# A change to a kernel

A Trainium2 kernel in raw Bass. Each change is traced through the code before it is run; then its result is given, and at the end why.

## The inputs

From the reference program:

~~~python
D_MODEL = 1024
BATCH = 1
SEQ = 512
DEPTH = 2
DEC_BATCH = 1
DEC_SEQ = 64
PAST_LEN = 128
CHUNK = 64
N_PAR_LAYERS = (DEPTH + 1) // 2
N_GM_LAYERS = DEPTH // 2
POOL_WINDOWS = (2, 4, 8, 16)
POOL_GROUPS = 4
POOL_GROUP_DIM = D_MODEL // 8
POOL_WIDTH = POOL_GROUPS * POOL_GROUP_DIM
POOL_STATE = max(POOL_WINDOWS) - 1
N_HEADS = 8
HEAD_DIM = D_MODEL // 16
N_KV_HEADS = 4
Q_PER_KV = N_HEADS // N_KV_HEADS
ATT_WIDTH = N_HEADS * HEAD_DIM
N_IDX_HEADS = 8
IDX_DIM = 64
TOPK_MAX = 256
Q_BLOCK = 128
ROPE_THETA = 500000.0
MIX_WIDTH = POOL_WIDTH + ATT_WIDTH
GM_CHUNK = 128
GM_HALF = D_MODEL
GM_GROUPS = 8
GM_GROUP_DIM = GM_HALF // GM_GROUPS
N_EXPERT_GROUPS = 4
EXPERTS_PER_GROUP = 8
N_EXPERTS = N_EXPERT_GROUPS * EXPERTS_PER_GROUP
TOPK_IN_GROUP = 2
D_EXPERT = D_MODEL // 4
MOE_BLOCK = 128
RMS_EPS = 1e-6
LN_EPS = 1e-5
kernel_name = "hybrid_pool_dsa_gmlp_hmoe_stream_step"
~~~

The reference program's inputs, by name, type and shape:

~~~text
x_prompt: float32 [1, 512, 1024]
x_sample: float32 [1, 64, 1024]
cache_k: float32 [1, 1, 128, 4, 64]
cache_v: float32 [1, 1, 128, 4, 64]
cache_idx_k: float32 [1, 1, 128, 64]
state_pool: float32 [1, 1, 15, 512]
norm_mix: float32 [2, 1024]
norm_ffn: float32 [2, 1024]
norm_final: float32 [1024]
par_w_in: float32 [1, 1024, 2120]
par_pool_w: float32 [1, 4, 128, 128]
par_pool_scale: float32 [1, 512]
par_w_out: float32 [1, 1024, 1024]
gm_w_in: float32 [1, 1024, 2048]
gm_ln_g: float32 [1, 1024]
gm_ln_b: float32 [1, 1024]
gm_ws: float32 [1, 8, 128, 128]
gm_bs: float32 [1, 8, 128]
gm_w_out: float32 [1, 1024, 1024]
moe_router_group: float32 [2, 1024, 4]
moe_router_expert: float32 [2, 1024, 32]
moe_w_gate: float32 [2, 32, 1024, 256]
moe_w_up: float32 [2, 32, 1024, 256]
moe_w_down: float32 [2, 32, 256, 1024]
~~~

## The kernel

This version passes the check below. Parts that the changes do not touch are left out, as marked.

~~~python
from contextlib import ExitStack
import numpy as np
import concourse.bass as bass
from concourse import mybir
F32 = mybir.dt.float32
F32R = mybir.dt.float32r
BF16 = mybir.dt.bfloat16
I32 = mybir.dt.int32
U32 = mybir.dt.uint32
ALU = mybir.AluOpType
ACT = mybir.ActivationFunctionType
AX = mybir.AxisListType
P = 128
D = 1024
C = D // P
TP, TS = 512, 64
T = TP + TS
PAST = 128
ROWS = [P] * (TP // P) + [TS]
T0 = [P * j for j in range(len(ROWS))]
NT = len(ROWS)
PW_ = 512
NG = 4
HIST = 15
NH, NKV, HD = 8, 4, 64
NIH = 8
QKV = 1608
QC = QKV // 4
OQ, OK_, OV, OQI, OKI, OWI = 0, 512, 768, 1024, 1536, 1600
NE, EG, NGRP = 32, 8, 4
FE = 256
BLK = 64
# ... lines 33 to 39 stand in the diff
NEG_SEL = -3.4e38
NEG = -1.0e30
LINE = HIST + TP + HIST + TS
XP0, XS0 = HIST, HIST + TP + HIST
HALF = T // 2
SCALE = HD ** -0.5
CON = {}
# ... lines 47 to 53 left out
def constants():
    con = np.zeros((P, NCON), np.float32)
    def put(name, a):
        lo, hi = CON[name]
# ... lines 58 to 81 left out
def build(nc, a, out):
    es = ExitStack()
    with es:
        sb = lambda name, shape, dt=F32: es.enter_context(nc.sbuf_tensor(name, shape, dt))
        sem = lambda name: es.enter_context(nc.semaphore(name))
        ps = [es.enter_context(nc.psum_tensor(f"bank{i}", [P, 512], F32)) for i in range(8)]
# ... lines 88 to 93 left out
        hT = sb("hT", [P, C, T])
        ring_at = place()
        ring = sb("ring", [P, 24576])
        mid = sb("mid", [P, 7168])
        dw_at = place()
        dw = sb("dw", [P, 2, C, 512])
# ... lines 100 to 103 left out
        pscale = sb("pscale", [P, NG])
# ... lines 105 to 107 left out
        cell = sb("cell", [1, 6])
        tab = sb("tab", [P, NPB, 2], I32)
        m8 = sb("m8", [P, 8])
        gates = sb("gates", [P, NT, 2])
        gix = sb("gix", [P, 2, 2], I32)
        six = sb("six", [P, 2, 2], I32)
        ovf = sb("ovf", [P, NOV + 2], I32)
        def c_(name, n=None):
            lo, hi = CON[name]
# ... lines 117 to 128 left out
        pool_out = rl.rearrange("p a n -> p (a n)").rearrange("p (a n) -> p a n", a=2)
        sm = cut(ring, 1024).rearrange("p (a n) -> p a n", a=2)
        pr = cut(ring, 1024).rearrange("p (a n) -> p a n", a=2)
        pT = cut(ring, 1024).rearrange("p (a n) -> p a n", a=2)
        kdc = pT.rearrange("p a n -> p (a n)")[:, 0:640].rearrange("p (a n) -> p a n", a=5)
        kd = cut(ring, 1024).rearrange("p (b a n) -> p b a n", b=2, a=4)
        at[0] = 8192
        R = cut(ring, NT * QKV).rearrange("p (j n) -> p j n", j=NT)
# ... lines 137 to 141 left out
        kic = cut(ring, 64)
# ... lines 143 to 148 left out
        wsr = ring[:, 20480:21504].rearrange("p (g n) -> p g n", g=8)
# ... lines 150 to 154 left out
        ckr = mid[:, 2048:2304]
        dT = mid[:, 0:4 * T].rearrange("p (g t) -> p g t", g=NG)
        line = mid[:, 2304:2304 + NG * LINE].rearrange("p (g t) -> p g t", g=NG)
# ... lines 158 to 211 left out
        s_con, s_small, s_xl = sem("con_loaded"), sem("small_loaded"), [sem(f"x_loaded{j}") for j in range(NT)]
        s_cache, s_gain, s_wr = sem("cache_loaded"), sem("gain_loaded"), sem("router_loaded")
        s_dw, s_dwf = [sem(f"dense_loaded{b}") for b in range(2)], sem("dense_used")
        s_pwl, s_gml = sem("pool_w_loaded"), sem("gmlp_small_loaded")
        s_ssq, s_h, s_tp, s_ht = sem("squares"), sem("rows_normed"), sem("rows_turned"), sem("hT_written")
# ... lines 217 to 220 left out
        s_res = sem("residual_added")
        s_pps, s_pev = sem("proj_done"), sem("proj_copied")
        s_dup, s_rope, s_tt, s_te = sem("keys_doubled"), sem("roped"), sem("heads_turned"), sem("heads_copied")
        s_is, s_ie, s_ia, s_mb = sem("index_scores"), sem("index_relu"), sem("index_added"), sem("mask_made")
        s_m0, s_pz = sem("mask0_made"), sem("line_zeroed")
        s_s, s_sm, s_nm, s_ex = sem("scores"), sem("scores_masked"), sem("neg_max"), sem("exp_done")
        s_pr, s_ptp, s_pte = sem("probs"), sem("probs_turned"), sem("probsT_copied")
        s_pv, s_oe = sem("pv_done"), sem("heads_out")
        s_pc, s_dt, s_yp, s_ype = sem("pool_chain"), sem("pool_diff"), sem("pool_y"), sem("pool_y_copied")
        s_pot, s_poe = sem("pool_state_turned"), sem("pool_state_copied")
# ... lines 231 to 237 left out
        s_wst, s_wsm, s_gps, s_gev = sem("ws_turned"), sem("ws_masked"), sem("gm_in_done"), sem("gelu_done")
# ... lines 239 to 243 left out
        s_xg = [[sem(f"gathered{l}{b}") for b in range(2)] for l in L2]
        s_sc = [[sem(f"scattered{l}{b}") for b in range(2)] for l in L2]
# ... lines 246 to 250 left out
        s_cry, o_cry = ([sem(f"{n}{l}") for l in L2] for n in ("carried", "ov_carried"))
        o_wgu, o_wd, o_xg, o_t, o_te, o_gu = ([sem(f"ov_{n}{l}") for l in L2] for n in
                                              ("gate_up_loaded", "down_loaded", "gathered", "turned", "xT", "gate_up"))
# ... lines 254 to 269 stand in the diff
        @block.sync
        def _(sp):
            def dense(q):
                if q >= 2:
                    sp.wait_ge(s_dwf, q - 1)
                if q < 4:
                    lo = PW_ + order(q)
                    src = a["par_w_in"][0, :, lo:lo + QC].rearrange("(p c) n -> p c n", c=C)
                elif q == 4:
                    src = a["par_w_in"][0, :, 0:PW_].rearrange("(p c) n -> p c n", c=C)
                elif q < 7:
                    src = a["par_w_out"][0, :, (q - 5) * 512:(q - 4) * 512].rearrange("(c p) n -> p c n", c=C)
                elif q < 11:
                    lo = [1024, 1536, 0, 512][q - 7]
                    src = a["gm_w_in"][0, :, lo:lo + 512].rearrange("(p c) n -> p c n", c=C)
                else:
                    src = a["gm_w_out"][0, :, (q - 11) * 512:(q - 10) * 512].rearrange("(p c) n -> p c n", c=C)
                sp.dma_start(dw[:, q % 2, :, 0:src.shape[2]], src).then_inc(s_dw[q % 2], 16)
            def load_gain(n):
                src = [a["norm_mix"][0], a["norm_ffn"][0], a["norm_mix"][1], a["norm_ffn"][1], a["norm_final"]][n]
                if n:
                    sp.wait_ge(s_h, NT * n)
                sp.dma_start(gain[:, :], src.partition_broadcast(P)).then_inc(s_gain, 16)
            def load_router(l):
                if l:
                    sp.wait_ge(s_lg, 1)
                sp.dma_start(wr[:, :, 0:4], a["moe_router_group"][l].rearrange("(p c) n -> p c n", c=C)).then_inc(s_wr, 16)
                sp.dma_start(wr[:, :, 4:36], a["moe_router_expert"][l].rearrange("(p c) n -> p c n", c=C)).then_inc(s_wr, 16)
            def gate_ups(l, e0, dst, signal, ks=(0, 1)):
                for k in ks:
                    for lo, w in ((0, "moe_w_gate"), (FE, "moe_w_up")):
                        sp.dma_start(dst[:, k, :, lo:lo + FE], a[w][l, bass.ds(e0 + k, 1)]
                                     .rearrange("e (p c) n -> p (e c) n", c=C)).then_inc(signal, 16)
            def downs(l, e0, dst, signal):
                for k in range(2):
                    sp.dma_start(dst[:, k], a["moe_w_down"][l, bass.ds(e0 + k, 1)]
                                 .rearrange("e (p c) n -> p (e c) n", c=2)).then_inc(signal, 16)
            def store_rows(n, l):
                for j in range(NT):
                    sp.wait_ge(s_h, NT * n + j + 1)
                    sp.dma_start(h_rows[l][T0[j]:T0[j] + ROWS[j], :], row(n, j)[0:ROWS[j], :]).then_inc(s_hst[j % 2], 16)
            def experts(l):
# ... lines 312 to 334 left out
                with sp.If(npairs > 0):
                    with sp.Fori(0, npairs) as m:
                        sp.wait_ge(o_d[l], m + 1)
                        es_ = [sp.value_load(ovf[0:1, bass.ds(2 * m + k, 1)], min_val=0, max_val=NE - 1) for k in range(2)]
                        for k, e in enumerate(es_):
                            for lo, w in ((0, "moe_w_gate"), (FE, "moe_w_up")):
                                sp.dma_start(wgu[1][:, k, :, lo:lo + FE], a[w][l, bass.ds(e, 1)]
                                             .rearrange("e (p c) n -> p (e c) n", c=C)).then_inc(o_wgu[l], 16)
# ... lines 343 to 350 left out
            def combine(l):
                sp.wait_ge(s_moe[l], 1)
                for j in range(NT):
# ... lines 354 to 369 stand in the diff
            load_router(0)
            sp.wait_ge(s_ssq, NT)
            sp.dma_start(pw[:, :, :], a["par_pool_w"][0].rearrange("g c d -> c g d")).then_inc(s_pwl, 16)
            load_gain(1)
            for q in range(2, 7):
                dense(q)
            sp.wait_ge(s_rope, 2 * NT)
            for o, lo, w in ((2, OK_, 256), (3, OV, 256), (4, OKI, 64)):
                dst = out[o][0, 0] if o == 4 else out[o][0, 0].rearrange("t h d -> t (h d)")
                sp.dma_start(dst.rearrange("(j p) n -> p j n", p=P), R[:, 0:4, lo:lo + w]).then_inc(s_kvo, 16)
                dst = out[o + 4][0, 0] if o == 4 else out[o + 4][0, 0].rearrange("t h d -> t (h d)")
                sp.dma_start(dst, R[0:TS, 4, lo:lo + w]).then_inc(s_kvo, 16)
            sp.wait_ge(s_poe, 1)
            for k in range(2):
                sp.dma_start(out[5 + 4 * k][0, 0], pool_out[0:HIST, k, :]).then_inc(s_poo, 16)
            sp.wait_ge(s_kvo, 16 * 6)
            sp.wait_ge(s_poo, 16 * 2)
            sp.wait_ge(s_pv, NU)
# ... lines 388 to 396 left out
            for b in range(2):
                sp.dma_start(*((lng, a["gm_ln_g"][0].partition_broadcast(P)) if b else
                               (lnb, a["gm_ln_b"][0].partition_broadcast(P)))).then_inc(s_gml, 16)
            sp.dma_start(wsr, a["gm_ws"][0].rearrange("g t s -> t g s")).then_inc(s_gml, 16)
# ... lines 401 to 403 left out
            sp.wait_ge(s_res, 15)
# ... lines 405 to 407 left out
            sp.dma_start(out[10][0, 0], v[0:TS, 4, :]).then_inc(s_gvo, 16)
# ... lines 409 to 430 left out
        def _(pool):
# ... lines 432 to 439 left out
            pool.memset(line[:, :, 0:HIST], 0.0).then_inc(s_pz, 1)
            link(pool.memset(index[:, 0, 0:P], 0.0))
            pool.memset(index[0:64, 0, 64:P], NEG).then_inc(s_m0, 1)
            pool.wait_ge(s_pev, NPROJ)
            pool.wait_ge(s_pz, 1)
            pool.wait_ge(s_te, 1)
            for g in range(NG):
# ... lines 447 to 453 left out
                pool.tensor_tensor(dst[:, XP0:XP0 + 16], src[:, XP0:XP0 + 16], c_("rcnt", NG)[:, g, :], ALU.mult)
                link(pool.tensor_scalar(dst[:, XP0 + 16:LINE], src[:, XP0 + 16:LINE], 1.0 / w, None, ALU.mult))
                pool.tensor_tensor(dT[:, g, 0:TP], dst[:, XP0:XP0 + TP], line[:, g, XP0:XP0 + TP], ALU.subtract)
                link(pool.tensor_tensor(dT[:, g, TP:T], dst[:, XS0:LINE], line[:, g, XS0:LINE], ALU.subtract))
                pool.nop().then_inc(s_dt, 1)
            def carry(signal, to, before):
                pool.wait_ge(signal, before)
                pool.tensor_tensor(cell[:, to:to + 1], cell[:, 4:5], cell[:, 5:6], ALU.add).then_inc(signal, 1)
# ... lines 462 to 473 stand in the diff
                take_index(six[:, b, :], l, i, n)
                pool.indirect_dma_start(y_rows[l], bass.IndirectOffsetOnAxis(ap=six[:, b, 1:2], axis=0), yb[:, b, :], None,
                                        bounds_check=2 * T - 1, oob_is_err=False).then_inc(s_sc[l][b], 16)
            def weights_low(q):
                for k in range(2):
                    pool.wait_ge(s_hi, 2 * (q - 7) + k + 1)
                    part = dw[:, q % 2, 4 * k:4 * k + 4, :]
# ... lines 481 to 486 left out
            for l in range(2):
# ... lines 488 to 491 left out
                gather(l, 0, 0, 0)
                gather(l, 1, 1, 1)
                def step(i, b):
                    gather(l, i + 2, b, 2 * i + 2, i + 1)
                    scatter(l, i, b, 2 * i + 3)
# ... lines 497 to 525 stand in the diff
                    for j in range(NT):
                        hT_low(j, s_ht, 2 * NT)
                    for q in range(8, 12):
# ... lines 529 to 533 left out
        def _(act):
            def copy(dst, src):
                return act.activation(dst, src, ACT.Copy)
            def split(q):
                act.wait_ge(s_dw[q % 2], 16 * (q // 2 + 1))
                if q in (8, 9):
                    act.wait_ge(s_res, 15)
                elif q > 9:
                    act.wait_ge(s_dwf, q - 1)
                for k in range(2):
                    copy(high[q - 7][:, 4 * k:4 * k + 4, :], dw[:, q % 2, 4 * k:4 * k + 4, :]).then_inc(s_hi, 1)
            def turned(j, parts):
# ... lines 546 to 550 left out
            def norm(n):
                def square(j):
                    if n == 0:
                        act.wait_ge(s_xl[j], 16)
                    else:
                        act.wait_ge(s_res, [0, 10, 15, 25, 30][n] - NT + j + 1)
                    act.activation(junk[0:ROWS[j], :], x[0:ROWS[j], j, :], ACT.Square, scale=D ** -0.5,
                                   accum_out=st[0:ROWS[j], j:j + 1]).then_inc(s_ssq, 1)
                    act.wait_ge(s_ssq, NT * n + j + 1)
                    act.activation(st[0:ROWS[j], 5 + j:6 + j], st[0:ROWS[j], j:j + 1], ACT.Sqrt, bias=eps[0:ROWS[j], 0:1]).then_inc(s_rs, 1)
                def hT_copy(j):
                    act.wait_ge(s_tp, NT * n + j + 1)
                    turned(j, n == 2).then_inc(s_ht, 1)
                square(0)
                for j in range(NT):
                    if j + 1 < NT:
                        square(j + 1)
                    if n < 4:
                        hT_copy(j)
            act.wait_ge(s_eps, 2)
            norm(0)
            for task in tasks:
                if task[0] == "proj":
# ... lines 574 to 580 stand in the diff
                    act.wait_ge(s_pps, n + 1)
                    acc = ps[4 + n % 4]
                    if m % 2 == 0:
                        copy(line[:, g, XP0:XP0 + HALF], acc[:, 0:HALF]).then_inc(s_pev, 1)
                    else:
                        copy(line[:, g, XP0 + HALF:XP0 + TP], acc[:, 0:TP - HALF])
                        copy(line[:, g, XS0:LINE], acc[:, TP - HALF:HALF]).then_inc(s_pev, 1)
                elif task[0] == "turn":
# ... lines 589 to 592 left out
                    if i == 0:
                        copy(kiTs[:, 0:PAST], b0[:, 0, :])
                        copy(line[:, :, XS0 - HIST:XS0], ps[0][:, 128:192].rearrange("p (g n) -> p g n", g=4)[:, :, 0:HIST])
                        copy(kTs[:, :, 0:PAST], b1).then_inc(s_te, 1)
                    elif i < 6:
# ... lines 598 to 600 left out
                        copy(dst, b1[:, 0, 0:ROWS[j]]).then_inc(s_te, 1)
                    else:
# ... lines 603 to 605 left out
                        copy(dst, b1[:, :, 0:ROWS[j]]).then_inc(s_te, 1)
# ... lines 607 to 614 left out
            def exp(u):
# ... lines 616 to 620 left out
                act.activation(pr[0:r, u % 2, 0:n], sm[0:r, u % 2, 0:n], ACT.Exp, bias=st[0:r, 10 + u % 2:11 + u % 2],
                               scale=SCALE, accum_out=st[0:r, 12 + u % 2:13 + u % 2]).then_inc(s_ex, 1)
            def probsT(u):
                b = u // NH
                act.wait_ge(s_ptp, u + 1)
                if u >= 2:
                    act.wait_ge(s_pv, u - 1)
                src, dst = (z.rearrange("p (c n) -> p c n", c=4) for z in (ps[u % 2][:, :], pT[:, u % 2, :]))
                if b < 4:
                    copy(dst[:, 0:b + 1, :], src[:, 0:b + 1, :]).then_inc(s_pte, 1)
                else:
                    copy(dst[:, 0, 0:TS], src[:, 0, 0:TS])
                    copy(dst[0:TS, 1, 0:TS], src[0:TS, 1, 0:TS]).then_inc(s_pte, 1)
            def heads(k):
# ... lines 635 to 640 stand in the diff
                    exp(u + 1)
# ... lines 642 to 658 stand in the diff
                act.activation(gsm[:, :, 1:2], gdf[:, :, 0:1], ACT.Exp).then_inc(s_ge, 1)
                def turned(i, b, first=False):
                    act.wait_ge(s_xt, i + 1 + PAIRS * l)
                    if not first:
                        act.wait_ge(s_gud, i - 1 + PAIRS * l)
                    for k in range(2):
                        ins = copy(xT[:, b, 4 * k:4 * k + 4, :], ps[k][:, :].rearrange("p (c t) -> p c t", c=4))
                    ins.then_inc(s_xte, 1)
                def rest(i, b, g, first=False, last=False):
# ... lines 668 to 674 left out
                    if not first:
                        act.wait_ge(s_sc[l][b], 16 * g)
                    copy(yb[:, b, 512:1024], ps[7][:, :]).then_inc(s_yea, 1)
# ... lines 678 to 686 left out
                npairs = act.value_load(ovf[0:1, NOV + 1:NOV + 2], min_val=0, max_val=NOV // 2)
                with act.If(npairs > 0):
                    with act.Fori(0, npairs) as m:
                        act.wait_ge(o_t[l], m + 1)
                        for k in range(2):
                            ins = copy(xT[:, 0, 4 * k:4 * k + 4, :], ps[k][:, :].rearrange("p (c t) -> p c t", c=4))
                        ins.then_inc(o_te[l], 1)
                        act.wait_ge(o_gu[l], m + 1)
                        act.activation(sg, ps[2][:, 0:FE], ACT.Silu).then_inc(o_sg[l], 1)
                        act.wait_ge(o_d[l], m + 2)
                        copy(yb[:, 0, 512:1024], ps[7][:, :]).then_inc(o_y[l], 1)
                with act.Else():
                    pass
            norm(1)
            experts(0)
            split(7)
            norm(2)
# ... lines 704 to 722 left out
            def gated(j):
                act.wait_ge(s_gt, j + 1)
                turned(j, True).then_inc(s_gte, 1)
# ... lines 726 to 741 left out
        def _(dve):
# ... lines 743 to 753 left out
            def norm(n, first=None):
                if first:
                    first(0)
                dve.wait_ge(s_gain, 16 * (n + 1))
                for j in range(NT):
                    r = ROWS[j]
                    if first and j + 1 < NT:
                        first(j + 1)
                    dve.wait_ge(s_rs, NT * n + j + 1)
                    inverse_root(r, st[0:r, j:j + 1], st[0:r, 5 + j:6 + j], 1e-6, st[0:r, 14 + j:15 + j])
                    if j >= 2 and n in (0, 2):
                        dve.wait_ge(s_tp, NT * n + j - 1)
                    dve.scalar_tensor_tensor(row(n, j)[0:r, :], x[0:r, j, :], st[0:r, 14 + j:15 + j], gain[0:r, :],
                                             ALU.mult, ALU.mult).then_inc(s_h, 1)
            def rope(j, lo, nh, dup, dst_n):
# ... lines 769 to 779 left out
                link(dve.tensor_tensor(x2, t[2], t[3], ALU.add))
                if j >= 2:
                    dve.wait_ge(s_tt, dst_n - 1)
                dve.tensor_copy(dup[0], dup[1]).then_inc(s_rope, 1)
# ... lines 784 to 796 stand in the diff
                                       R[0:ROWS[j], j, OKI:OKI + HD].unsqueeze(1).to_broadcast([ROWS[j], 2, HD])), j + 1)
            def index_add(b):
                r, n = ROWS[b], nkeys(b)
                acc = index[0:r, b, 0:n]
                for h in range(NIH):
                    u = IDX_TILES.index(b) * NIH + h
                    dve.wait_ge(s_ie, u + 1)
                    wi = R[0:r, b, OWI + h:OWI + h + 1]
                    if h == 0:
                        dve.tensor_scalar(acc, rl[0:r, u % 2, 0:n], wi, None, ALU.mult).then_inc(s_ia, 1)
                    else:
                        dve.scalar_tensor_tensor(acc, rl[0:r, u % 2, 0:n], wi, acc, ALU.mult, ALU.add).then_inc(s_ia, 1)
                    dve.wait_ge(s_ia, u + 1)
            def top_k(b):
                r, n = ROWS[b], nkeys(b)
                acc = index[0:r, b, 0:n]
# ... lines 813 to 817 left out
                dve.tensor_scalar(acc, acc, 0.5 * (NEG_SEL + NEG_ADM), NEG, ALU.is_gt, ALU.mult).then_inc(s_mb, 1)
# ... lines 819 to 821 left out
            for j in range(NT):
                dve.wait_ge(s_pev, 3 * NT + j + 1)
# ... lines 824 to 829 left out
            def masked(u):
# ... lines 831 to 839 left out
                dve.tensor_tensor_reduce(sm[0:r, u % 2, 0:n], ps[2 + u % 2][0:r, 0:n], index[0:r, b, 0:n], 1.0, -3.0e38,
                                         ALU.add, ALU.max, st[0:r, 20 + u % 2:21 + u % 2]).then_inc(s_sm, 1)
# ... lines 842 to 852 left out
            for u in range(NU):
                if u + 1 < NU:
                    masked(u + 1)
                normed(u)
            def dense_out(k):
                for n in range(2 * NT):
                    hf, j = n // NT, n % NT
# ... lines 860 to 866 stand in the diff
                link(dve.memset(lgp, NEG))
                link(dve.tensor_copy(ls, ps[4][:, 0:180].rearrange("p (j n) -> p j n", j=NT)))
                link(dve.tensor_copy(lgp[:, :, 0:4], ls[:, :, 0:4]))
# ... lines 870 to 873 left out
                link(dve.tensor_tensor(lem, bc("egrp"), igf.to_broadcast([P, NT, NE]), ALU.not_equal))
                link(dve.scalar_tensor_tensor(lem, lem, NEG, ls[:, :, 4:36], ALU.mult, ALU.add))
# ... lines 876 to 883 left out
                dve.tensor_tensor(mbf, oh[0], oh[1], ALU.add).then_inc(s_m, 1)
# ... lines 885 to 914 left out
                dve.tensor_scalar(tab[:, :, :], ps[5][:, 192:192 + 2 * NPB].rearrange("p (q v) -> p q v", v=2), float(OOB), None,
                                  ALU.add).then_inc(s_tabc, 1)
# ... lines 917 to 922 left out
                dve.tensor_scalar(ovf[:, NOV + 1:NOV + 2], ovf[:, NOV + 1:NOV + 2], 1, None, ALU.logical_shift_right).then_inc(s_ovf, 1)
# ... lines 924 to 929 left out
            def experts(l):
                def pair(i, b, g, first=False):
# ... lines 932 to 940 left out
                    if not first:
                        dve.wait_ge(s_sc[l][b], 16 * g)
# ... lines 943 to 949 left out
                npairs = dve.value_load(ovf[0:1, NOV + 1:NOV + 2], min_val=0, max_val=NOV // 2)
                with dve.If(npairs > 0):
                    with dve.Fori(0, npairs) as m:
                        dve.wait_ge(o_sg[l], m + 1)
                        dve.tensor_tensor(hh, sg, ps[2][:, FE:2 * FE], ALU.mult).then_inc(o_h[l], 1)
                        dve.wait_ge(o_ht[l], m + 1)
                        dve.tensor_copy(hhT[:, 0], ps[4][:, 0:256].rearrange("p (c n) -> p c n", c=2)).then_inc(o_hte[l], 1)
                        dve.wait_ge(o_d[l], m + 2)
                        dve.tensor_copy(yb[:, 0, 0:512], ps[6][:, :]).then_inc(o_y[l], 1)
                with dve.Else():
                    pass
            def combine(l, j):
                r = ROWS[j]
                dve.wait_ge(s_cl[j], 16 * (l + 1))
                link(dve.scalar_tensor_tensor(x[0:r, j, :], cb[0:r, j, 0, :], gates[0:r, j, 0:1], x[0:r, j, :],
                                              ALU.mult, ALU.add))
                dve.scalar_tensor_tensor(x[0:r, j, :], cb[0:r, j, 1, :], gates[0:r, j, 1:2], x[0:r, j, :],
                                         ALU.mult, ALU.add).then_inc(s_res, 1)
            def zero_logits(l):
                dve.wait_ge(s_res, 15 * l + 10)
# ... lines 970 to 976 left out
            dve.wait_ge(s_wst, 1)
# ... lines 978 to 981 left out
            dve.wait_ge(s_gml, 48)
            for j in range(NT):
# ... lines 984 to 994 left out
                dve.scalar_tensor_tensor(v[0:r, j, :], v[0:r, j, :], st[0:r, 51 + j:52 + j], lnb[0:r, :], ALU.mult, ALU.add).then_inc(s_ln, 1)
            def mix_out(j):
                r = ROWS[j]
                dve.wait_ge(s_mx, j + 1)
                if j == 0:
                    dve.wait_ge(s_small, 32)
# ... lines 1001 to 1026 left out
        def _(pe):
            def turn(dst, src, k):
                return pe.transpose(dst, src, ident[0:k, 0:k])
            def norm_turn(n, j):
                r = ROWS[j]
                pe.wait_ge(s_h, NT * n + j + 1)
                if j >= 2:
                    pe.wait_ge(s_ht, NT * n + j - 1)
                for c in range(C):
# ... lines 1036 to 1043 stand in the diff
                         for left, right in ((hTh, high[q - 7]), (hTh, dwl[:, q % 2]), (hTl, high[q - 7]))]
# ... lines 1045 to 1050 stand in the diff
                    pe.wait_ge(s_lo, 2 * (q - 6))
                pe.wait_ge(s_dw[q % 2], 16 * (q // 2 + 1))
            for task in tasks:
                if task[0] == "proj":
                    _, q, j = task
                    n, r = NT * q + j, ROWS[j]
                    if j == 0:
                        dense_ready(q)
# ... lines 1059 to 1068 stand in the diff
                elif task[0] == "pool":
                    m = task[1]
                    n, g = 20 + m, m // 2
                    if m == 0:
                        dense_ready(4)
                    pe.wait_ge(s_pev, n - 3)
                    for c in range(C):
                        ins = pe.matmul(ps[4 + n % 4][:, 0:HALF], dw[:, 0, c, g * P:(g + 1) * P],
                                        hT[:, c, (m % 2) * HALF:(m % 2 + 1) * HALF], start=(c == 0), stop=(c == C - 1))
                    ins.then_inc(s_pps, 1)
                    if m == 7:
                        pe.wait_ge(s_pps, n + 1)
                        pe.nop().then_inc(s_dwf, 1)
                elif task[0] == "turn":
# ... lines 1083 to 1085 left out
                    if i == 0:
                        pe.wait_ge(s_ht, NT)
                        pe.wait_ge(s_dup, 1)
# ... lines 1089 to 1107 left out
                else:
# ... lines 1109 to 1114 left out
                    lo = 64 * (h % 2)
                    keys = kiTs if b == 4 else kiT
                    pe.matmul(ps[2 + u % 2][0:ROWS[b], 0:nkeys(b)], qiT[lo:lo + 64, h // 2, T0[b]:T0[b] + ROWS[b]],
                              keys[lo:lo + 64, 0:nkeys(b)], start=True, stop=True).then_inc(s_is, 1)
            def scores(u):
                b, h = u // NH, u % NH
                if u >= 2:
                    pe.wait_ge(s_sm, u - 1)
                else:
                    pe.wait_ge(s_ie, 4 * NIH)
                    pe.wait_ge(s_te, 11)
                lo, g = 64 * (h % 2), h // 2
                keys = kTs if b == 4 else kT
                pe.matmul(ps[2 + u % 2][0:ROWS[b], 0:nkeys(b)], qT[lo:lo + 64, g, T0[b]:T0[b] + ROWS[b]],
                          keys[lo:lo + 64, g, 0:nkeys(b)], start=True, stop=True).then_inc(s_s, 1)
            def chunks(b):
                if b == 4:
                    return [(P, vc[:, :]), (TS, R[0:TS, 4, OV:OV + 256])]
                return [(P, R[:, c, OV:OV + 256]) for c in range(b + 1)]
            def probs_turn(u):
                b = u // NH
                r = ROWS[b]
                pe.wait_ge(s_pr, u + 1)
                if u >= 2:
                    pe.wait_ge(s_pte, u - 1)
# ... lines 1140 to 1172 stand in the diff
                else:
# ... lines 1174 to 1179 stand in the diff
                    q, r = 5 + 6 * k + hf, ROWS[j]
                    if j == 0:
                        dense_ready(q)
# ... lines 1183 to 1194 stand in the diff
                        pe.nop().then_inc(s_dwf, 1)
            def route(l):
                n = 2 * l + 1
                pe.wait_ge(s_wr, 32 * (l + 1))
                for j in range(NT + 1):
                    if j < NT:
                        norm_turn(n, j)
                    if j:
                        i, r = j - 1, ROWS[j - 1]
                        pe.wait_ge(s_ht, NT * n + i + 1)
# ... lines 1205 to 1228 left out
            def experts(l):
# ... lines 1230 to 1250 left out
                def turned(i, b, g, first=False):
                    pe.wait_ge(s_xg[l][b], 16 * g)
# ... lines 1253 to 1287 left out
                with pe.If(npairs > 0):
                    with pe.Fori(0, npairs) as m:
                        pe.wait_ge(o_xg[l], 16 * m + 16)
                        turn_rows(0).then_inc(o_t[l], 1)
# ... lines 1292 to 1297 left out
                        pe.wait_ge(o_wd[l], 32 * m + 32)
                        down(0).then_inc(o_d[l], 1)
                with pe.Else():
# ... lines 1301 to 1320 stand in the diff
                if j == 0:
                    dense_ready(q)
                if n >= 4:
# ... lines 1324 to 1326 left out
                split_product(ps[4 + n % 4][0:r, :], q, j).then_inc(s_gps, 1)
# ... lines 1328 to 1341 left out
            def gated_turn(j):
# ... lines 1343 to 1346 left out
                    pe.wait_ge(s_gte, j - 1)
                for c in range(C):
                    ins = turn(ps[2 * (j % 2) + c // 4][:, (c % 4) * P:(c % 4) * P + r], v[0:r, j, c:D:C], r)
# ... lines 1350 to 1355 stand in the diff
            gm_in(3 * NT)
            for j in range(NT):
                if j + 1 < NT:
# ... lines 1359 to 1382 left out
~~~

## The check

Each version is built for the chip and then run in the instruction-level simulator with its race detector on. The run must end, and the outputs must be finite and agree with the reference within bounds. A version can fail by a data race, a semaphore race, a deadlock, NaN or inf, wrong values, a read of memory that it has not written, or a refusal by the build. The simulator fills memory that was never written with NaN and refuses most reads of bytes that still belong to an earlier tile.

## Change 1, to the kernel above

~~~diff
--- before.py
+++ after.py
@@ -33,7 +33,7 @@
 PAIRS = NE * BLK // P
 MAIN = NE * BLK
 NOV = 18
-NPB = PAIRS + NOV // 2
+NPB = PAIRS + NOV // 2 + 1
 OOB = 1 << 15
 TK_P, TK_S = 128, 48
 NEG_ADM = -3.0e38
@@ -254,16 +254,18 @@
         o_sg, o_h, o_ht, o_hte, o_d, o_y, o_sc = ([sem(f"ov_{n}{l}") for l in L2] for n in
                                                   ("silu", "hidden", "hid_turned", "hiddenT", "down", "y", "scattered"))
         IDX_TILES = [1, 2, 3, 4]
-        tasks = [("turn", 0)]
-        tasks += [("proj", q, j) for q in (0, 1) for j in range(NT)]
+        tasks = [("proj", 0, 0), ("proj", 0, 1), ("turn", 0)] + [("proj", 0, j) for j in range(2, NT)]
+        tasks += [("proj", 1, j) for j in range(NT)]
         tasks += [("proj", 2, 0)] + [("turn", 1 + j) for j in range(NT)]
         idx = lambda b: [("index", (b - 1) * NIH + h) for h in range(NIH)]
         tasks += idx(1) + [("proj", 2, 1), ("proj", 2, 2)] + idx(2) + [("proj", 2, 3), ("proj", 2, 4), ("proj", 3, 0)]
         tasks += idx(3) + [("proj", 3, j) for j in range(1, NT)] + [("pool", m) for m in range(4)]
         tasks += [("turn", 6 + j) for j in range(NT)] + idx(4) + [("pool", m) for m in range(4, 8)]
         NPROJ = 28
+        out_bank = lambda k, n: ps[4 + (n + (0 if k else 2)) % 4]
         nkeys = lambda b: PAST + TS if b == 4 else P * (b + 1)
         NU = NT * NH
+        POOL_U = 22
         def order(q):
             return (3 - q) * QC
         block = es.enter_context(nc.Block())
@@ -354,16 +356,17 @@
                     sp.dma_start(cb[0:ROWS[j], j], y_rows[l][2 * T0[j]:2 * (T0[j] + ROWS[j]), :]
                                  .rearrange("(p k) n -> p k n", k=2)).then_inc(s_cl[j], 16)
             sp.dma_start(x[:, 0, :], a["x_prompt"][0, 0:P, :]).then_inc(s_xl[0], 16)
+            load_gain(0)
             sp.dma_start(con[:, :], a["con"]).then_inc(s_con, 16)
-            load_gain(0)
-            for j in range(1, 4):
+            sp.dma_start(x[:, 1, :], a["x_prompt"][0, P:2 * P, :]).then_inc(s_xl[1], 16)
+            dense(0)
+            for j in range(2, 4):
                 sp.dma_start(x[:, j, :], a["x_prompt"][0, P * j:P * j + P, :]).then_inc(s_xl[j], 16)
             sp.dma_start(x[0:TS, 4, :], a["x_sample"][0]).then_inc(s_xl[4], 16)
             sp.dma_start(kic, a["cache_idx_k"][0, 0]).then_inc(s_cache, 16)
             sp.dma_start(ckr, a["cache_k"][0, 0].rearrange("s h d -> s (h d)")).then_inc(s_cache, 16)
             sp.dma_start(vc, a["cache_v"][0, 0].rearrange("s h d -> s (h d)")).then_inc(s_cache, 16)
             sp.dma_start(sp15[:, :], a["state_pool"][0, 0]).then_inc(s_cache, 16)
-            dense(0)
             dense(1)
             sp.dma_start(pscale[:, :], a["par_pool_scale"][0].rearrange("(g p) -> p g", p=P), allow_slow_non_contiguous=True).then_inc(s_small, 16)
             sp.dma_start(gbias[:, :], a["gm_bs"][0].rearrange("g t -> t g"), allow_slow_non_contiguous=True).then_inc(s_small, 16)
@@ -462,12 +465,12 @@
             def take_index(dst, l, i, n):
                 pool.tensor_copy(dst, tab[:, bass.ds(i, 1), :].rearrange("p a v -> p (a v)")).then_inc(s_cry[l], 1)
                 carry(s_cry[l], 2 * l, 2 * n + 1)
-            def gather(l, i, b, n, turned=None):
+            def gather(l, i, b, n, turned=None, signal=None):
                 if turned is not None:
                     pool.wait_ge(s_xt, turned + PAIRS * l)
                 take_index(gix[:, b, :], l, i, n)
                 pool.indirect_dma_start(xg[:, b, :], None, h_rows[l], bass.IndirectOffsetOnAxis(ap=gix[:, b, 0:1], axis=0),
-                                        bounds_check=T - 1, oob_is_err=False).then_inc(s_xg[l][b], 16)
+                                        bounds_check=T - 1, oob_is_err=False).then_inc(signal or s_xg[l][b], 16)
             def scatter(l, i, b, n):
                 pool.wait_ge(s_yea, i + 1 + PAIRS * l)
                 pool.wait_ge(s_yed, i + 1 + PAIRS * l)
@@ -497,29 +500,35 @@
                 with pool.Fori(0, PAIRS // 2 - 1) as r:
                     step(2 * r, 0)
                     step(2 * r + 1, 1)
-                scatter(l, PAIRS - 2, 0, 2 * PAIRS - 2)
-                scatter(l, PAIRS - 1, 1, 2 * PAIRS - 1)
+                gather(l, PAIRS, 0, 2 * PAIRS - 2, PAIRS - 1, o_xg[l])
+                scatter(l, PAIRS - 2, 0, 2 * PAIRS - 1)
+                scatter(l, PAIRS - 1, 1, 2 * PAIRS)
                 pool.wait_ge(s_ovf, l + 1)
                 npairs = pool.value_load(ovf[0:1, NOV + 1:NOV + 2], min_val=0, max_val=NOV // 2)
                 with pool.If(npairs > 0):
+                    pool.tensor_tensor(cell[:, 2 * l + 1:2 * l + 2], cell[:, 4:5], cell[:, 5:6], ALU.add).then_inc(o_cry[l], 1)
                     with pool.Fori(0, npairs) as m:
-                        pool.tensor_copy(gix[:, 0, :], tab[:, bass.ds(m + PAIRS, 1), :].rearrange("p a v -> p (a v)")).then_inc(o_cry[l], 1)
-                        carry(o_cry[l], 2 * l + 1, 6 * m + 1)
+                        pool.wait_ge(o_t[l], m + 1)
+                        carry(o_cry[l], 2 * l + 1, 7 * m + 1)
+                        pool.tensor_copy(gix[:, 0, :], tab[:, bass.ds(m + PAIRS + 1, 1), :].rearrange("p a v -> p (a v)")).then_inc(o_cry[l], 1)
+                        carry(o_cry[l], 2 * l + 1, 7 * m + 3)
                         pool.indirect_dma_start(xg[:, 0, :], None, h_rows[l], bass.IndirectOffsetOnAxis(ap=gix[:, 0, 0:1], axis=0),
                                                 bounds_check=T - 1, oob_is_err=False).then_inc(o_xg[l], 16)
                         pool.wait_ge(o_y[l], 2 * m + 2)
                         pool.wait_ge(s_sc[l][0], 16 * PAIRS // 2)
-                        carry(o_cry[l], 2 * l + 1, 6 * m + 2)
+                        carry(o_cry[l], 2 * l + 1, 7 * m + 4)
                         pool.tensor_copy(six[:, 0, :], tab[:, bass.ds(m + PAIRS, 1), :].rearrange("p a v -> p (a v)")).then_inc(o_cry[l], 1)
-                        carry(o_cry[l], 2 * l + 1, 6 * m + 4)
+                        carry(o_cry[l], 2 * l + 1, 7 * m + 6)
                         pool.indirect_dma_start(y_rows[l], bass.IndirectOffsetOnAxis(ap=six[:, 0, 1:2], axis=0), yb[:, 0, :], None,
                                                 bounds_check=2 * T - 1, oob_is_err=False).then_inc(o_sc[l], 16)
                         pool.wait_ge(o_sc[l], 16 * m + 16)
-                        carry(o_cry[l], 2 * l + 1, 6 * m + 5)
+                        pool.wait_ge(o_xg[l], 16 * m + 32)
+                        carry(o_cry[l], 2 * l + 1, 7 * m + 7)
                 with pool.Else():
                     pass
                 for b in range(2):
                     pool.wait_ge(s_sc[l][b], 16 * PAIRS // 2)
+                pool.wait_ge(o_xg[l], 16)
                 pool.nop().then_inc(s_moe[l], 1)
                 if l == 0:
                     weights_low(7)
@@ -574,7 +583,12 @@
                     _, q, j = task
                     n = NT * q + j
                     act.wait_ge(s_pps, n + 1)
-                    copy(R[0:ROWS[j], j, order(q):order(q) + QC], ps[4 + n % 4][0:ROWS[j], 0:QC]).then_inc(s_pev, 1)
+                    if ROWS[j] == P:
+                        copy(R[:, j, order(q):order(q) + QC], ps[4 + n % 4][:, 0:QC]).then_inc(s_pev, 1)
+                    else:
+                        h = QC // 2
+                        copy(R[0:TS, j, order(q):order(q) + h], ps[4 + n % 4][0:TS, 0:h])
+                        copy(R[0:TS, j, order(q) + h:order(q) + QC], ps[4 + n % 4][TS:P, 0:h]).then_inc(s_pev, 1)
                 elif task[0] == "pool":
                     m = task[1]
                     g, n = m // 2, 20 + m
@@ -635,6 +649,17 @@
                 b, g = k // NKV, k % NKV
                 act.wait_ge(s_pv, 2 * k + 2)
                 copy(hT[:, 4 + g, T0[b]:T0[b] + ROWS[b]], ps[4 + k % 2][:, 0:ROWS[b]]).then_inc(s_oe, 1)
+            def pool_state():
+                act.wait_ge(s_pot, 1)
+                for k in range(2):
+                    ins = copy(pool_out[0:HIST, k, :], ps[6 + k][0:HIST, :])
+                ins.then_inc(s_poe, 1)
+                act.wait_ge(s_small, 32)
+            def pool_map(m):
+                act.wait_ge(s_yp, m + 1)
+                g = m // 2
+                act.activation(hT[:, g, (m % 2) * HALF:(m % 2 + 1) * HALF], ps[6 + m % 2][:, 0:HALF], ACT.Copy,
+                               scale=pscale[:, g:g + 1]).then_inc(s_ype, 1)
             exp(0)
             for u in range(NU):
                 if u + 1 < NU:
@@ -642,17 +667,11 @@
                 probsT(u)
                 if u % 2 == 0 and u:
                     heads(u // 2 - 1)
+                if u == POOL_U + 1:
+                    pool_state()
+                elif POOL_U + 1 < u <= POOL_U + 9:
+                    pool_map(u - POOL_U - 2)
             heads(NU // 2 - 1)
-            act.wait_ge(s_pot, 1)
-            for k in range(2):
-                ins = copy(pool_out[0:HIST, k, :], ps[6 + k][0:HIST, :])
-            ins.then_inc(s_poe, 1)
-            act.wait_ge(s_small, 32)
-            for m in range(8):
-                act.wait_ge(s_yp, m + 1)
-                g = m // 2
-                act.activation(hT[:, g, (m % 2) * HALF:(m % 2 + 1) * HALF], ps[6 + m % 2][:, 0:HALF], ACT.Copy,
-                               scale=pscale[:, g:g + 1]).then_inc(s_ype, 1)
             def experts(l):
                 act.wait_ge(s_nrm4, l + 1)
                 act.activation(gex[:, :, :], ls[:, :, 0:4], ACT.Exp)
@@ -784,13 +803,15 @@
             dve.wait_ge(s_con, 16)
             dve.tensor_copy(cbf[:, 0, :], c_("upper"))
             dve.tensor_copy(cbf[:, 1, :], c_("ones")).then_inc(s_bf, 1)
-            dve.wait_ge(s_cache, 64)
-            dve.tensor_copy(kdc[:, 0, :].rearrange("p (b n) -> p b n", b=2), kic.unsqueeze(1).to_broadcast([P, 2, HD]))
-            for g in range(NKV):
-                ins = dve.tensor_copy(kdc[:, 1 + g, :].rearrange("p (b n) -> p b n", b=2),
-                                      ckr[:, g * HD:(g + 1) * HD].unsqueeze(1).to_broadcast([P, 2, HD]))
-            ins.then_inc(s_dup, 1)
-            norm(0)
+            def double_cached(j):
+                if j == 3:
+                    dve.wait_ge(s_cache, 64)
+                    dve.tensor_copy(kdc[:, 0, :].rearrange("p (b n) -> p b n", b=2), kic.unsqueeze(1).to_broadcast([P, 2, HD]))
+                    for g in range(NKV):
+                        ins = dve.tensor_copy(kdc[:, 1 + g, :].rearrange("p (b n) -> p b n", b=2),
+                                              ckr[:, g * HD:(g + 1) * HD].unsqueeze(1).to_broadcast([P, 2, HD]))
+                    ins.then_inc(s_dup, 1)
+            norm(0, double_cached)
             for j in range(NT):
                 dve.wait_ge(s_pev, NT + j + 1)
                 rope(j, OQI, NIH + 1, (kdi[0:ROWS[j], j % 2, :].rearrange("p (b n) -> p b n", b=2),
@@ -860,7 +881,11 @@
                     r = ROWS[j]
                     dve.wait_ge(s_ops, 10 * k + n + 1)
                     xs = x[0:r, j, hf * 512:hf * 512 + 512]
-                    dve.tensor_tensor(xs, xs, ps[4 + n % 4][0:r, :], ALU.add).then_inc(s_res, 1)
+                    if k or r == P:
+                        dve.tensor_tensor(xs, xs, out_bank(k, n)[0:r, :], ALU.add).then_inc(s_res, 1)
+                    else:
+                        dve.tensor_tensor(xs[:, 0:256], xs[:, 0:256], out_bank(k, n)[0:r, 0:256], ALU.add)
+                        dve.tensor_tensor(xs[:, 256:512], xs[:, 256:512], out_bank(k, n)[r:P, 0:256], ALU.add).then_inc(s_res, 1)
             def route(l):
                 bc = lambda name: c_(name)[:, 0:NE].unsqueeze(1).to_broadcast([P, NT, NE])
                 dve.wait_ge(s_lg, l + 1)
@@ -1036,8 +1061,8 @@
                     ins = turn(ps[2 * (j % 2) + c // 4][:, (c % 4) * P:(c % 4) * P + r], row(n, j)[0:r, c:D:C], r)
                 ins.then_inc(s_tp, 1)
             pe.wait_ge(s_con, 16)
-            for j in range(NT):
-                norm_turn(0, j)
+            norm_turn(0, 0)
+            norm_turn(0, 1)
             def split_product(acc, q, j):
                 cols = slice(T0[j], T0[j] + ROWS[j])
                 steps = [(c, left, right) for c in range(C)
@@ -1045,6 +1070,17 @@
                 for n, (c, left, right) in enumerate(steps):
                     ins = pe.matmul(acc, left[:, c, cols], right[:, c, :],
                                     start=(n == 0), stop=(n == len(steps) - 1))
+                return ins
+            def plain_product(bank, q, j, w):
+                r = ROWS[j]
+                for c in range(C):
+                    lhs = hT[:, c, T0[j]:T0[j] + r]
+                    if r == P:
+                        ins = pe.matmul(bank[:, 0:w], lhs, dw[:, q % 2, c, 0:w], start=(c == 0), stop=(c == C - 1))
+                        continue
+                    for k in range(2):
+                        ins = pe.matmul(bank[64 * k:64 * k + 64, 0:w // 2], lhs, dw[:, q % 2, c, k * w // 2:(k + 1) * w // 2],
+                                        start=(c == 0), stop=(c == C - 1))
                 return ins
             def dense_ready(q):
                 if q >= 7:
@@ -1059,10 +1095,10 @@
                     pe.wait_ge(s_ht, j + 1)
                     if n >= 4:
                         pe.wait_ge(s_pev, n - 3)
-                    for c in range(C):
-                        ins = pe.matmul(ps[4 + n % 4][0:r, 0:QC], hT[:, c, T0[j]:T0[j] + r], dw[:, q % 2, c, 0:QC],
-                                        start=(c == 0), stop=(c == C - 1))
-                    ins.then_inc(s_pps, 1)
+                    plain_product(ps[4 + n % 4], q, j, QC).then_inc(s_pps, 1)
+                    if q == 0 and j < 2:
+                        for i in ((2,), (3, 4))[j]:
+                            norm_turn(0, i)
                     if j == NT - 1:
                         pe.wait_ge(s_pps, n + 1)
                         pe.nop().then_inc(s_dwf, 1)
@@ -1140,33 +1176,28 @@
                 for c, (k, _) in enumerate(chunks(b)):
                     ins = turn(ps[u % 2][0:k, c * P:c * P + r], pr[0:r, u % 2, c * P:c * P + k], r)
                 ins.then_inc(s_ptp, 1)
-            def values(u):
-                b, h = u // NH, u % NH
-                r, k2, lo = ROWS[b], u // 2, 64 * (h % 2)
-                pe.wait_ge(s_pte, u + 1)
+            def values(k2):
+                b, g = k2 // NKV, k2 % NKV
+                r = ROWS[b]
+                pe.wait_ge(s_pte, 2 * k2 + 2)
                 if k2 >= 2:
                     pe.wait_ge(s_oe, k2 - 1)
                 else:
                     pe.wait_ge(s_pev, NPROJ)
                 ch = chunks(b)
-                g = h // 2
                 for c, (k, vals) in enumerate(ch):
-                    ins = pe.matmul(ps[4 + k2 % 2][lo:lo + 64, 0:r], vals[:, g * HD:(g + 1) * HD],
-                                    pT[0:k, u % 2, c * P:c * P + r], start=(c == 0), stop=(c == len(ch) - 1))
-                ins.then_inc(s_pv, 1)
-            scores(0)
-            scores(1)
-            for u in range(NU):
-                probs_turn(u)
-                if u + 2 < NU:
-                    scores(u + 2)
-                values(u)
-            for g in range(NG):
-                turn(ps[6][0:HIST, g * P:(g + 1) * P], line[:, g, XP0 + TP - HIST:XP0 + TP], P)
-                ins = turn(ps[7][0:HIST, g * P:(g + 1) * P], line[:, g, LINE - HIST:LINE], P)
-            ins.then_inc(s_pot, 1)
-            pe.wait_ge(s_pwl, 16)
-            for m in range(8):
+                    for i in range(2):
+                        ins = pe.matmul(ps[4 + k2 % 2][64 * i:64 * i + 64, 0:r], vals[:, g * HD:(g + 1) * HD],
+                                        pT[0:k, i, c * P:c * P + r], start=(c == 0), stop=(c == len(ch) - 1))
+                        if c == len(ch) - 1:
+                            ins.then_inc(s_pv, 1)
+            def pool_state():
+                for g in range(NG):
+                    turn(ps[6][0:HIST, g * P:(g + 1) * P], line[:, g, XP0 + TP - HIST:XP0 + TP], P)
+                    ins = turn(ps[7][0:HIST, g * P:(g + 1) * P], line[:, g, LINE - HIST:LINE], P)
+                ins.then_inc(s_pot, 1)
+                pe.wait_ge(s_pwl, 16)
+            def pool_map(m):
                 pe.wait_ge(s_dt, m // 2 + 1)
                 if m < 2:
                     pe.wait_ge(s_poe, 1)
@@ -1174,6 +1205,18 @@
                     pe.wait_ge(s_ype, m - 1)
                 pe.matmul(ps[6 + m % 2][:, 0:HALF], pw[:, m // 2, :], dT[:, m // 2, (m % 2) * HALF:(m % 2 + 1) * HALF],
                           start=True, stop=True).then_inc(s_yp, 1)
+            scores(0)
+            scores(1)
+            for u in range(NU):
+                probs_turn(u)
+                if u + 2 < NU:
+                    scores(u + 2)
+                if u % 2:
+                    values(u // 2)
+                if u == POOL_U:
+                    pool_state()
+                elif POOL_U < u <= POOL_U + 8:
+                    pool_map(u - POOL_U - 1)
             def dense_out(k, ready):
                 for n in range(2 * NT):
                     hf, j = n // NT, n % NT
@@ -1183,12 +1226,8 @@
                     ready(n, j)
                     if n >= 4:
                         pe.wait_ge(s_res, 15 * k + n - 3)
-                    if k:
-                        ins = split_product(ps[4 + n % 4][0:r, :], q, j)
-                    else:
-                        for c in range(C):
-                            ins = pe.matmul(ps[4 + n % 4][0:r, :], hT[:, c, T0[j]:T0[j] + r], dw[:, q % 2, c, :],
-                                            start=(c == 0), stop=(c == C - 1))
+                    acc = out_bank(k, n)
+                    ins = split_product(acc[0:r, :], q, j) if k else plain_product(acc, q, j, 512)
                     ins.then_inc(s_ops, 1)
                     if j == NT - 1:
                         pe.wait_ge(s_ops, 10 * k + n + 1)
@@ -1301,20 +1340,20 @@
                     pass
             def mixer_ready(n, j):
                 if n < NT:
-                    pe.wait_ge(s_oe, NKV * (j + 1))
+                    pe.wait_ge(s_oe, NKV * (j + 1) if n < 2 else NU // 2)
                 if n == 0:
                     pe.wait_ge(s_ype, 8)
-                    pe.wait_ge(s_oe, NU // 2)
             dense_out(0, mixer_ready)
             route(0)
             experts(0)
-            for j in range(NT):
-                norm_turn(2, j)
-            pe.wait_ge(s_gml, 48)
-            pe.wait_ge(s_ht, 3 * NT)
-            for g in range(8):
-                ins = turn(ps[g // 4][:, (g % 4) * P:(g % 4 + 1) * P], wsr[:, g, :], P)
-            ins.then_inc(s_wst, 1)
+            norm_turn(2, 0)
+            norm_turn(2, 1)
+            def ws_turn():
+                pe.wait_ge(s_gml, 48)
+                pe.wait_ge(s_ht, 3 * NT)
+                for g in range(8):
+                    ins = turn(ps[g // 4][:, (g % 4) * P:(g % 4 + 1) * P], wsr[:, g, :], P)
+                ins.then_inc(s_wst, 1)
             def gm_in(n):
                 q, j = 7 + n // NT, n % NT
                 r = ROWS[j]
@@ -1350,6 +1389,10 @@
                 ins.then_inc(s_gt, 1)
             for n in range(2 * NT):
                 gm_in(n)
+                if n + 2 < NT:
+                    norm_turn(2, n + 2)
+                elif n == NT - 1:
+                    ws_turn()
             for j in range(NT):
                 gm_in(2 * NT + j)
                 mix(j)
~~~

### Trace

1. Hunks in order.
 - NPB 25→26 (tab, ps[5] table columns).
 - Task order: turn 0 after two proj tasks. out_bank, POOL_U are new.
 - SP load order: gain, dense(0) earlier.
 - gather gets a signal. The overflow gather is prefetched (gix, xg slot 0, o_xg, o_cry, tab rows).
 - ACT: R copy split for the 64-row tile. pool_state and pool_map move into the attention loop (rl, hT, ps[6], ps[7]).
 - DVE: cached-key doubling moves into norm(0). dense_out residual add is split.
 - PE: norm_turn interleaved, plain_product, values by head pair, pool work in the loop, out_bank, mixer_ready, ws_turn moved.

2. NPB. PAIRS = 32*64/128 = 16 and NOV//2 = 9, so NPB = 26 and the table read is `ps[5][:,192:192+2*NPB]`, columns 192 to 243 of 512. The last trip, m=8, prefetches row 8+16+1 = 25, inside tab. The producing matmul is in left-out lines; the read shown follows NPB. An empty row reads OOB = 32768 by the `float(OOB)` add, above `bounds_check=T - 1`, so its gather moves nothing and still signals.

3. s_cry. Each take_index adds 1, then carry waits 2n+1 and adds 1. Main numbers: gathers 0 and 1, steps i=0..13 use 2i+2 and 2i+3, ending at 29. The new gather uses 30 and the scatters 31 and 32: contiguous. gather(PAIRS) waits s_xt 15, i.e. pair 14, the last user of slot 0, has been turned.

4. o_cry. The leading tensor_tensor gives 1. Trip m=0: wait 1→2, copy 3, wait 3→4, wait 4→5, copy 6, wait 6→7, wait 7→8. Trip 1 starts at 7+1 = 8. The last trip m=8 starts at 57 and ends at 64. Exact each time.

5. Does o_xg let two gathers mix? PE waits 16m+16, turns, and raises o_t to m+1. Pool waits that before the next gather, and ends the trip on 16m+32. Only one is in flight. With npairs = 0 the closing `pool.wait_ge(o_xg[l], 16)` drains it.

6. The old overflow gather sat behind the s_yea and s_yed waits in Pool, so PE was ordered behind evacuation of ps[6] and ps[7]. Is that lost? ACT copies pair 15 out of ps[7] before raising o_te, and DVE copies ps[6] before raising o_h; both queues are FIFO by the Trainium skill's PSUM page. PE's overflow down needs hhT, which follows both. The order stands. For yb slot 0 against the scatter of pair 14, that scatter was not awaited by the old gather either; any ACT or DVE wait on it is in left-out lines.

7. Start-up. PE: turns 0 and 1, proj(0,0) into bank 4, turn 2 (s_ht≥1), proj(0,1) into bank 5, turn 3 (s_ht≥2), turn 4 (s_ht≥3), then turn task 0 with s_ht 5 and s_dup. ACT finishes norm(0), waiting s_tp 5, before any task; PE reaches that without a pev wait. DVE runs double_cached(3) during j=2, needing only s_cache 64, loaded by SP without a wait. No cycle. proj(0,4) waits s_pev 1, given by ACT's first task. The ACT and PE lists share `tasks`.

8. plain_product with r=64: w=402, halves of 201 at columns 0 and 201; outputs at partitions 0 and 64, columns 0:201. Two groups are open in one bank, each with its own start. By the Trainium skill's PSUM page a zero region is bank × written quadrants; quadrants 0-1 and 2-3 are separate, so neither clears the other. ACT reads [0:64] and [64:128] into R[0:64], with QC//2 = 201 matching. For w=512 the halves are 256 and DVE adds those. That DVE op has one PSUM and one SBUF input, so the page on quadrants of two SBUF inputs does not bite.

9. values(k2). For k2=0 it runs at u=1, after s_pte 2. Both halves accumulate in ps[4] on separate quadrants; s_pv goes to 1 then 2. probsT(2) waits s_pv 1 (slot 0 read), probsT(3) waits 2 (slot 1 read). Middle, k2=11 at u=23: needs s_oe 10, heads(9), done by ACT at u=20. Last, k2=19 at u=39: s_oe 18, heads(17), at ACT u=36. heads(19) waits s_pv 40. All reachable.

10. Pool work in the loop. PE u=22 writes ps[6], ps[7]; their task readers are gone by values' s_pev 28. ACT u=23 waits s_pot, and PE's pool_map(0) at u=23 follows values(11), which needs probsT(23), which ACT does before pool_state. pool_map(2) at u=25 needs s_ype 1, from ACT u=24, whose exp(25) uses scores issued at PE u=23. pool_map(7) is PE u=30, ACT u=31. No ring of waits. hT writes come after every proj and pool matmul on PE.

11. pool_out aliases rl. Is index_add(4) still reading rl when ACT writes at u=23? masked(0) is defined and called after the index section in DVE's printed order; s_pot at u=22 lies behind s_pr, thus behind masked and normed on DVE. The exact call of index_add(4) is left out, but the printed layout puts it before masked.

12. dense_out(0): n=0,1 use banks 6,7, free at s_ype 8; n=2 uses bank 4 after s_oe 20; n=4 reuses 6 after s_res 1. hT columns for n=1 need s_oe 8: waited. route's ps[4] reset waits s_res 10.

13. gMLP: gm_in(0) now precedes the s_ht 15 wait. Its per-tile readiness is in left-out lines (after `if n >= 4`). norm_turn(2,4) waits s_ht 13 and is issued after gm_in(2), which needs no s_gev; gm_in(4) needs s_gev 1, which ACT can give after norm(2), as turn 4 is already issued. ws_turn writes ps[0], ps[1] after s_ht 15. Whether early gelu rows share bytes with wsr is decided by left-out lines.

14. Forecast: no fault follows from the printed lines. The riskiest new access is the overflow prefetch into xg slot 0, closed by the s_xt 15 wait and the 7m chain; remaining doubt is the unseen aliases and per-tile waits of step 13. A pass is expected.

Verdict before the run: it passes the check (chance of passing: 77 in 100).

### Result

The version failed with a data race.

~~~text
RaceCondition: Single-core race (core 0)
WRITE(mid) without proper synchronization with prior op READ(mid) that updates scattered10 to 128, but this WRITE only waited on scattered10 >= 112. The prior op is SDMA packets on SWDGE queue 0 (qPoolDynamic) engines 0,1,2,3,4,5,6,7,8,9,10,11,12,13,14,15 (#64 on engine 0).
Prior Instruction I-1010 :  PL DMACopy out=[dt.float32@y_rows1_set:[[1024, 1152], [1, 1024]]] in=[dt.float32@mid_set+4096:[[7168, 128], [1, 1024]], dt.int32@six_set+1:[[4, 128], [1, 1]], R[Pool_val_1151_1008]] queue=qPoolDynamic mode=Copy oob_is_err=False cce_op=AluOpType.bypass single_packet=False ant_dge_precooked=False  update:S[scattered10]+=16
Current Instruction I-3819 : DVE TensorCopy wait:S[ov_down1]>=R[DVE_tmp_3816] out=[dt.float32@mid_set+4096:[[7168, 128], [1, 512]]] in=[dt.float32@bank6_set:[[512, 128], [1, 512]]]  update:S[ov_y1]++1
~~~

## Trying a fix

DVE's overflow copy from ps[6] to yb slot 0 writes bytes read by layer 1's eighth slot-0 scatter, pair 14, which raises s_sc[1][0] to 128; DVE had waited only for 112. Formerly, the overflow gather followed that scatter on Pool's ring, so the scatter's reads preceded the gather's writes and o_xg. The change issues the gather before scatter(PAIRS - 2), cutting that order. Step 6 missed it. The same slip recurs between trips: gather m + 1 now precedes scatter m, so o_xg can release the next yb writes before o_sc reaches 16m + 16. ACT's ps[7] copy is exposed likewise. Both writers need s_sc at 128 and o_sc at 16m. Waiting there, not before the gather, retains the prefetch.

~~~diff
--- before.py
+++ after.py
@@ -713,4 +713,6 @@
                         act.wait_ge(o_gu[l], m + 1)
                         act.activation(sg, ps[2][:, 0:FE], ACT.Silu).then_inc(o_sg[l], 1)
+                        act.wait_ge(s_sc[l][0], 16 * PAIRS // 2)
+                        act.wait_ge(o_sc[l], 16 * m)
                         act.wait_ge(o_d[l], m + 2)
                         copy(yb[:, 0, 512:1024], ps[7][:, :]).then_inc(o_y[l], 1)
@@ -980,4 +982,6 @@
                         dve.wait_ge(o_ht[l], m + 1)
                         dve.tensor_copy(hhT[:, 0], ps[4][:, 0:256].rearrange("p (c n) -> p c n", c=2)).then_inc(o_hte[l], 1)
+                        dve.wait_ge(s_sc[l][0], 16 * PAIRS // 2)
+                        dve.wait_ge(o_sc[l], 16 * m)
                         dve.wait_ge(o_d[l], m + 2)
                         dve.tensor_copy(yb[:, 0, 0:512], ps[6][:, :]).then_inc(o_y[l], 1)
~~~

Every overflow write to yb slot 0 now follows the last main scatter and the previous overflow scatter. Scatter m itself waits for o_y at 2m + 2, after both new waits, so later o_sc increments are ordered and no circular wait appears. On trip 0 the o_sc bound is zero. The remaining risk is another buffer or count in left-out lines that relied on the old gather order; a pass is likely. Chance of passing: 85 in 100.

The patched version passed the check.

The run confirms that the patch is accepted, not which wait does what. The `s_sc` pair cures the reported race. The `o_sc` pair was not tested alone, and its hazard between trips was never reported; whether PE already orders it rests on left-out lines. The forecast's "follows the last main scatter" holds for slot 0 only: pair 15's is not awaited. The overlap of these copies with those scatters is given up; the prefetch stays. No chip ran it.

## Why change 1 failed

The deciding rule is on the Trainium skill's DMA page: when a later descriptor of one engine's queue completes, an earlier one has finished reading, though not writing. SWDGE makes all 16 engines post, so the old gather's full count covered the scatter's read on each of them, and PE's waits passed this on. A chip would be exposed too: nothing orders the accesses, so pair 14 could scatter overflow values (not run).

The trace in hindsight. Step 6 met the right pair and let it go: "For yb slot 0 against the scatter of pair 14, that scatter was not awaited by the old gather either". No semaphore was awaited, but the old gather's place on the queue gave the order. The step took the lack of an explicit wait for a lack of protection, then deferred to unseen waits.

The printed code showed the difference: the diff moves the gather above both scatters, and the overflow loop prints `dve.wait_ge(o_d[l], m + 2)` directly before `dve.tensor_copy(yb[:, 0, 0:512], ps[6][:, :])`. Against pair 14's scatter only trip m = 0 loses cover, since the gather for m = 1 is issued after that scatter.

The trace also did not ask about the scatters inside the loop. The old loop issued the gather for trip m + 1 after `pool.wait_ge(o_sc[l], 16 * m + 16)`; the new one issues it before trip m's own scatter of `yb[:, 0, :]`. No run reported that pair, and the PE lines that might order it are left out, so it is a likely hazard and not a shown one.

Step 14 was wrong to forecast no fault. The `s_xt` 15 wait and the 7m chain that it names help to order xg, gix and six, and do not make DVE or ACT wait for a scatter's read of yb. The recounted chains of steps 3 and 4 hold.

To carry over. When a prefetch moves a DMA ahead of another on the same queue, list which buffer reuses relied on its completion to show that the earlier DMA had finished reading, and, where as here no drain or barrier stands between, find, before each overwrite by a compute engine, a wait on that DMA's own semaphore or on the full count of a DMA that still follows it in every ring it uses.
